# A change to a kernel

A Trainium2 kernel in raw Bass for eight cores. Each change is traced through the code before it is run; then its result is given, and at the end why.

## The inputs

From the reference program:

~~~python
D_MODEL = 1024
BATCH = 2
SEQ = 8192
DEPTH = 1
CHUNK = 64
N_LEFT_CHUNKS = 8
BAND = (N_LEFT_CHUNKS + 1) * CHUNK
MIX_WIDTH = D_MODEL
CONV_WIDTH = MIX_WIDTH // 2
ATTN_WIDTH = MIX_WIDTH - CONV_WIDTH
HEAD_DIM = 64
N_HEADS = ATTN_WIDTH // HEAD_DIM
CONV_KERNEL = 31
MAX_REL = 128
D_FF = 2816
FFN_CONV_KERNEL = 3
IN_COLS = 2 * CONV_WIDTH + 3 * ATTN_WIDTH
EPS = 1e-6
NEG_INF = -1e30
kernel_name = "chunk_causal_conformer_hybrid_block"
def setup_inputs(seed: int = 0) -> dict:
    key = jax.random.key(seed)
    ks = jax.random.split(key, 20)
    L = DEPTH
    nrm = jax.random.normal
    f32 = jnp.float32
    return {
        "x": nrm(ks[0], (BATCH, SEQ, D_MODEL), f32),
        "norm_mix_pre": 1.0 + 0.05 * nrm(ks[1], (L, D_MODEL), f32),
        "w_in": nrm(ks[2], (L, D_MODEL, IN_COLS), f32) * D_MODEL ** -0.5,
        "conv_dw_w": nrm(ks[3], (L, CONV_KERNEL, CONV_WIDTH), f32) * CONV_KERNEL ** -0.5,
        "conv_dw_b": 0.01 * nrm(ks[4], (L, CONV_WIDTH), f32),
        "conv_ln_g": 1.0 + 0.05 * nrm(ks[5], (L, CONV_WIDTH), f32),
        "conv_ln_b": 0.01 * nrm(ks[6], (L, CONV_WIDTH), f32),
        "rel_bias": 0.5 * nrm(ks[7], (L, N_HEADS, 2 * MAX_REL + 1), f32),
        "w_out": nrm(ks[8], (L, MIX_WIDTH, D_MODEL), f32) * MIX_WIDTH ** -0.5,
        "norm_mix_post": 1.0 + 0.05 * nrm(ks[9], (L, D_MODEL), f32),
        "norm_ffn_pre": 1.0 + 0.05 * nrm(ks[10], (L, D_MODEL), f32),
        "w_up": nrm(ks[11], (L, D_MODEL, 2 * D_FF), f32) * D_MODEL ** -0.5,
        "ffn_dw_w": nrm(ks[12], (L, FFN_CONV_KERNEL, 2 * D_FF), f32) * FFN_CONV_KERNEL ** -0.5,
        "ffn_dw_b": 0.01 * nrm(ks[13], (L, 2 * D_FF), f32),
        "w_down": nrm(ks[14], (L, D_FF, D_MODEL), f32) * D_FF ** -0.5,
        "norm_ffn_post": 1.0 + 0.05 * nrm(ks[15], (L, D_MODEL), f32),
    }
~~~

## The kernel

This version passes the check below. Parts that the changes do not touch are left out, as marked.

~~~python
import itertools
import numpy as np
from contextlib import ExitStack
import concourse.bass as bass
import concourse.mybir as mybir
from concourse.bass_utils import run_bass_kernel_spmd
F32 = mybir.dt.float32
BF16 = mybir.dt.bfloat16
AF = mybir.ActivationFunctionType
ALU = mybir.AluOpType
D = 1024
NT = 21
NQ = 17
OWN = 2048
DFF = 2816
EPS = 1e-6
NB = 53200
NH = 260
NO = 257
QL = 32
class Waiter:
    def __init__(self, eng):
        self.eng = eng
        self.passed = {}
    def wait_ge(self, sem, n):
        if n > 0 and self.passed.get(sem.name, 0) < n:
            self.eng.wait_ge(sem, n)
            self.passed[sem.name] = n
def plan_projections():
    jobs, count, flip = [], {"act": 0, "dve": 0}, 0
    for g, kinds in ((0, "kkkkvvvv"), (1, "kkkkqqqqv"), (2, "kkkkqqqqvvvv")):
        seen = {"k": 0, "q": 0, "v": 0}
        for kind in kinds:
            copies = []
            for _ in range(2 if (g, kind) == (0, "k") else 1):
                eng = ("dve", "act")[flip % 2]
                flip += 1
                count[eng] += 1
                copies.append((eng, count[eng]))
            jobs.append((g, kind, seen[kind], copies))
            seen[kind] += 1
    return jobs, count, flip
STEPS = [(g, hp, pk) for g in range(2, 6) for hp in range(4) for pk in range(5)]
NS = len(STEPS)
NP = NS // 2
PACKS = [[(0, 0, 1), (5, 1, 3)], [(1, 0, 2), (6, 2, 2)], [(2, 0, 3), (7, 3, 1)], [(3, 0, 4)], [(4, 0, 4)]]
NEAR = [(slice(0, 3), 0, 3), (slice(1, 4), 0, 3), (slice(2, 4), 0, 2), (slice(0, 4, 3), 2, 2), (slice(0, 2), 1, 2)]
class Copy:
    def __init__(self, bank, eng, job):
        self.bank, self.eng, self.job, self.n = bank, eng, job, None
VALUES = ((0, 1), (2, 3), (4,), (5, 6, 7), (8, 9))
DVE_JOBS = (18, 20, 23, 25, 28, 30)
CENTERED = {0: [0], 1: [1], 4: [2], 6: [3], 9: [4], 11: [5], 14: [6], 16: [7]}
SCALED = {2: [0, 1], 7: [2, 3], 12: [4, 5], 17: [6, 7]}
TANH = {18: 0, 20: 1, 21: 2, 23: 3, 25: 4, 26: 5, 28: 6, 30: 7}
FIRST_OUT = {35: 0, 36: 1, 37: 2, 38: 3}
SWISH = {19: 0, 21: 1, 22: 2, 24: 3, 26: 4, 27: 5, 29: 6, 31: 7}
Z_STORE = {2: 0, 7: 1, 12: 2, 17: 3}
Z_LOAD = {4: 0, 9: 1, 14: 2, 19: 3}
# ... lines 60 to 73 left out
ORDER = list(range(5, 17)) + [4] + list(range(17, 21)) + [0, 1, 2, 3]
GROUP0 = {0: 0, 1: 4, 2: 5, 3: 9, 4: 13, 5: 17}
def plan_glu():
    out = []
    def block(g, c, h, inside=(), behind=()):
        out.extend([("gate", (g, c, h)), ("sig", (g, c, h))])
        out.extend(inside)
        out.extend([("val", (g, c, h)), ("mul", (g, c, h))])
        out.extend(behind)
    T, Q, U, C, W = [lambda i, k=k: (k, i) for k in ("tile", "square", "norm", "cast", "wqkv")]
# ... lines 84 to 113 left out
GLU = plan_glu()
BLOCK = {}
MIX = {}
# ... lines 117 to 121 left out
N_BLOCK, N_MIX = len(BLOCK), len(MIX)
def tokens(g, h):
    if g == 1:
        return 96, 32
    return (0, 512) if h is None else (256 * h, 256)
E_AT = {3: 0, 5: 1, 7: 2, 11: 3, 13: 4, 15: 5, 17: 6, 19: 7}
HALO_SCORE = {19: 0, 21: 1, 23: 2, 25: 3}
HALO_AV = {21: 0, 23: 1, 25: 2, 27: 3}
SEQ = [(H, j, iv) for H in range(2) for j in range(22) for iv in range(2)]
NRING, PF = 8, 6
def build_program():
    nc = bass.Bass("TRN2", target_bir_lowering=False)
    dr = lambda name, shape, dt=F32, kind="ExternalInput": nc.dram_tensor(name, shape, dt, kind=kind).ap()
    xw = dr("xw", [NT * 128, D])
    flag_d = dr("flag", [128, 1])
    w_glu_d = dr("w_glu", [128, 8 * 1024])
    w_qkv_d = dr("w_qkv", [D, 1536])
# ... lines 139 to 151 left out
    h1s = nc.dram_tensor("h1s", [OWN, D], F32).ap()
    scr1 = nc.dram_tensor("scr1", [4, 128, 8, NH], BF16).ap()
    scr2 = nc.dram_tensor("scr2", [4, 8, 128, NO], F32).ap()
    with ExitStack() as es:
        big = es.enter_context(nc.sbuf_tensor("big", [128, NB], F32))
        PS = es.enter_context(nc.psum_tensor("ps", [128, 8, 512], F32))
        sem = lambda name: es.enter_context(nc.semaphore(name))
        sems = lambda name, n: [sem("%s%d" % (name, i)) for i in range(n)]
        def view(off, shape, dt):
            n = int(np.prod(shape))
            nb = n * (4 if dt == F32 else 2)
            assert off % 4 == 0 and nb % 4 == 0 and off + nb <= NB * 4, (off, nb)
            ap = big[:, off // 4:(off + nb) // 4]
            if dt != F32:
                ap = ap.bitcast(dt)
            if len(shape) == 2:
                ap = ap.rearrange("p (a b) -> p a b", a=shape[0])
            elif len(shape) == 3:
                ap = ap.rearrange("p (a b c) -> p a b c", a=shape[0], b=shape[1])
            return ap
# ... lines 172 to 175 left out
        gbB = view(5120, [1024], F32)
# ... lines 177 to 183 left out
        def newstats(n):
            i = cols[0]
            cols[0] += n
            assert cols[0] <= 448
            return [stat[:, i + k:i + k + 1] for k in range(n)]
# ... lines 189 to 196 left out
        ss2, ms2, rs2 = newstats(NQ), newstats(NQ), newstats(NQ)
        ss3, ms3, rs3 = newstats(NQ), newstats(NQ), newstats(NQ)
        ss4, ms4, rs4 = newstats(17), newstats(17), newstats(16)
        E = view(12288, [8, 4, 128], BF16)
        kT = view(28672, [4, 13 * 128], BF16)
# ... lines 202 to 206 left out
        T = [view(64000 + i * 5120, [20, 16, 8], BF16) for i in range(4)]
        hin = view(84480, [4, 8, NH], BF16)
        conv_outT = view(74240, [4, OWN], BF16)
        attn_outT = view(90752, [4, OWN], BF16)
        attn_h = view(107136, [4, 32], BF16)
        conv_h = view(12264, [4, 2], BF16)
# ... lines 213 to 220 left out
        uT = {2: view(124800, [8, 512], BF16), 1: view(132992, [8, 128], BF16), 0: view(135040, [8, 512], BF16)}
        for i in range(3):
            uT[3 + i] = view(176256 + i * 8192, [8, 512], BF16)
        W_qkv = view(151680, [8, 1536], BF16)
# ... lines 225 to 234 left out
        ones = view(60032, [128], F32)[0:1, :]
        g_row = gbB[0:1, :]
        wst = [view(o, [1024], F32) for o in (84480, 88576, 92672, 96768, 100864, 80384, 143232, 147328)]
        W_out = view(176256, [8, 1024], BF16)
        xt4 = [view(o, [1024], F32) for o in (151680, 155776, 159872, 116352, 120448)]
        h1r4 = [view(o, [1024], F32) for o in (163968, 168064, 172160, 201472)]
        ub4 = [view(108160 + i * 2048, [1024], BF16) for i in range(3)]
        junk4 = view(114304, [1024], BF16)
        u2T = view(12288, [8, 2052], BF16)
        W_down = view(45184, [22, 1024], BF16)
        act_T = view(90240, [22, 1024], BF16)
        wring = [view(135296 + i * 2048, [8, 128], BF16) for i in range(NRING)]
        tA = [view(176256 + i * 4224, [1026], F32) for i in range(3)]
# ... lines 248 to 258 left out
        psb = lambda b: PS[:, b, :]
        psb16 = lambda b: PS[:, b, :].bitcast(BF16)
        two = lambda ap: ap.rearrange("p (a b) -> p a b", a=2)
        group_of = lambda w: 0 if w < 4 else (1 if w == 4 else 2 + (w - 5) // 4)
        def tile_dst(i):
            w = ORDER[i]
            g = group_of(w)
            j = w - GROUP0[g]
            return uT[g][:, :, j * 128:(j + 1) * 128]
# ... lines 268 to 271 left out
        d_xu, d_h1w, d_wup, d_wdown = sems("d_xu", 5), sems("d_h1w", 4), sems("d_wup", NRING), sem("d_wdown")
        d_at = sems("d_at", 4)
# ... lines 274 to 277 left out
        wo_first, wo_mm, tr2, up_mm, dn_mm = sem("wo_first"), sem("wo_mm"), sem("tr2"), sem("up_mm"), sem("dn_mm")
        warmed, sq1, cp1, sig, cpa, expE = sem("warmed"), sem("sq1"), sem("cp1"), sem("sig"), sem("cpa"), sem("expE")
        hexp, csq, lnst, pexp, tanh_s = sem("hexp"), sem("csq"), sem("lnst"), sem("pexp"), sem("tanh_s")
        sq2, sq3, cp2, xs_cp, ta_s, gelu_s, sq4 = sem("sq2"), sem("sq3"), sem("cp2"), sem("xs_cp"), sem("ta_s"), sem("gelu_s"), sem("sq4")
        ones_set, gain_cp, idb, u1, wg_cast, glu = sem("ones_set"), sem("gain_cp"), sem("idb"), sem("u1"), sem("wg_cast"), sem("glu")
        cpd, T_set, far_neg, E_mask, hmul, hrec, hnorm, hcopy = sem("cpd"), sem("T_set"), sem("far_neg"), sem("E_mask"), sem("hmul"), sem("hrec"), sem("hnorm"), sem("hcopy")
        cadd, cbf, var_s, centered, scaled, reord = sem("cadd"), sem("cbf"), sem("var_s"), sem("centered"), sem("scaled"), sem("reord")
        pmul, orec, onorm = sem("pmul"), sem("orec"), sem("onorm")
        gmul2, h1_s, u2_s, tap1, tap0, ffmul, omul, oadd = sem("gmul2"), sem("h1_s"), sem("u2_s"), sem("tap1"), sem("tap0"), sem("ffmul"), sem("omul"), sem("oadd")
        nh1_set, mean1, rstd1, vones, vflag, halved, affine = sem("nh1_set"), sem("mean1"), sem("rstd1"), sem("vones"), sem("vflag"), sem("halved"), sem("affine")
        mean2, rstd2, mean3, rstd3, mean4, rstd4, edge_s = sem("mean2"), sem("rstd2"), sem("mean3"), sem("rstd3"), sem("mean4"), sem("rstd4"), sem("edge_s")
        seq_b, count, flip = plan_projections()
        copies_b = dict(count)
        jobs = plan_attention(count)
        in_kv = {}
        for c in jobs.values():
            in_kv[c.job] = c
        of_copy = {"act": cpa, "dve": cpd}
        job_i = {}
        for g in (3, 4, 5):
            for j in range(4):
                job_i[(g, "v", j)] = len(job_i) + 1
            for c in range(4):
                job_i[(g, "k", c)] = len(job_i) + 1
                job_i[(g, "q", c)] = len(job_i) + 1
        pair = lambda i: 2 * ((i + 1) % 3)
        rows = lambda i: 128 if i else 2
        PU = [PS[:, 3 * i:3 * i + 3, :] for i in range(2)]
        PU2 = [PS[:, 2 * i:2 * i + 2, :] for i in range(3)]
        PD = PS[:, 6:8, :]
        down_bank = lambda tile: 6 if tile % 2 == 0 else 2
        h1w_count = lambda i: 16 * (i // 4 + (1 if i % 4 else 0))
        fill_cols = lambda H: (3, 0, 342) if H == 0 else (2, 2, 512)
        tail_at = {2 * k: NQ + k for k in range(7)}
        multiplied = lambda i: (wo_first, 1) if i == 1 else (wo_mm, max(i, 1))
        def copy_parts(job):
            g, kind, j = job
            if kind == "v":
                return V1[:, slot_of(GROUP0[g] + j), :, 0:64], lambda b: psb(b).rearrange("p (h d) -> p h d", h=8)
            if kind == "k":
                s = slot_of(GROUP0[g]) * 128
                n = 128 if g == 1 else 512
                return kT[:, j, s:s + n], lambda b: psb(b)[:, :n]
            if g == 1:
                return qh[:, j, :], lambda b: psb(b)[:, :QL]
            return qT[g % 2][:, j, :], lambda b: psb(b)[:, :]
        block_bank = {}
        job_bank, halo_bank, hav_bank = {}, {}, {}
# ... lines 326 to 332 left out
            if n in HALO_AV:
                hav_bank[HALO_AV[n]] = next(turn)
        HALO_OUT_BANK = next(turn)
        def b_copy(n, x):
            g, kind, j, _ = seq_b[n - 1]
            if (g, kind) == (0, "k"):
                return (kT[:, j, 0:384], psb(job_bank[n])[:, 128:512]) if x else (kT[:, j, 12 * 128:13 * 128], psb(job_bank[n])[:, 0:128])
            dst, src = copy_parts((g, kind, j))
            return dst, src(job_bank[n])
        def pe_program():
            pe, at = nc.tensor, Waiter(nc.tensor)
            free = {}
            ring = [0]
            def take_bank():
                b = ring[0] % 6
                ring[0] += 1
                if b in free:
                    at.wait_ge(*free[b])
                return b
            def tile_transposes(i):
                ub, pt = ubr[i % 4], psb16(6 + i % 2)
                at.wait_ge(u1, i + 1)
                at.wait_ge(idb, 1)
                at.wait_ge(cp1, i - 1)
                for k in range(8):
                    ins = pe.transpose(out=pt[:, k * 128:(k + 1) * 128], in_=ub[:, k * 128:(k + 1) * 128], identity=ident_b)
                ins.then_inc(tr1, 1)
# ... lines 360 to 382 left out
            for n, (g, kind, j, cs) in enumerate(seq_b, 1):
                at.wait_ge(cp1, tiles_of[g])
                b = take_bank()
                for k in range(8):
                    if kind == "v":
                        ins = pe.matmul(psb(b), lhsT=uT[g][:, k, j * 128:(j + 1) * 128], rhs=W_qkv[:, k, 1024:1536], start=(k == 0), stop=(k == 7))
                    else:
                        lo, N = (96, QL) if (g, kind) == (1, "q") else (0, 128 if g == 1 else 512)
                        col = j * 128 + (512 if kind == "k" else 0)
                        ins = pe.matmul(psb(b)[:, :N], lhsT=W_qkv[:, k, col:col + 128], rhs=uT[g][:, k, lo:lo + N], start=(k == 0), stop=(k == 7))
                ins.then_inc(qkv_mm, 1)
                eng, m = cs[-1]
                free[b] = made[(g, kind, j)] = (of_copy[eng], m)
                if n in HALO_SCORE:
                    hp = HALO_SCORE[n]
                    for key in ((0, "k", hp), (1, "k", hp), (1, "q", hp)):
                        at.wait_ge(*made[key])
                    hb = [take_bank(), take_bank()]
                    for x in range(5):
                        kk = slot_of(4 - x) * 128
                        for hh in range(2):
                            p0 = hh * 64
                            ins = pe.matmul(psb(hb[hh])[:, x * QL:(x + 1) * QL], lhsT=kT[p0:p0 + 64, hp, kk:kk + 128], rhs=qh[p0:p0 + 64, hp, :],
                                            start=(x == 0), stop=(x == 4), skip_group_check=True)
# ... lines 407 to 410 left out
                if n in HALO_AV:
# ... lines 412 to 414 left out
                    at.wait_ge(*made[(1, "v", 0)])
                    at.wait_ge(vflag, 2)
                    at.wait_ge(hmul, 2 * hp + 2)
                    b, px = take_bank(), pT_h[hp % 2]
# ... lines 419 to 431 left out
            def channel_sums(u):
                at.wait_ge(cp1, NT)
                at.wait_ge(cbf, u + 1)
                at.wait_ge(csq, 2 * u + 2)
                for j in range(2):
                    blk = 2 * u + j
                    for bank, src in ((6, cb_ring[u % 3]), (7, csq_ring[u % 3])):
                        ins = pe.matmul(psb(bank)[:, :NO], lhsT=smat, rhs=src[:, j, :], start=(blk == 0), stop=(blk == 31))
                ins.then_inc(sums_mm, 1)
# ... lines 441 to 460 left out
            def take_gen(c):
                if c.bank in held:
                    at.wait_ge(of_copy[held[c.bank].eng], held[c.bank].n)
                else:
                    at.wait_ge(csq, 32)
                held[c.bank] = c
            def job_block(c):
                g, kind, j = c.job
                take_gen(c)
                for k in range(8):
                    if kind == "v":
                        lhs, rhs = uT[g][:, k, j * 128:(j + 1) * 128], W_qkv[:, k, 1024:1536]
                    else:
                        col = j * 128 + (512 if kind == "k" else 0)
                        lhs, rhs = W_qkv[:, k, col:col + 128], uT[g][:, k, 0:512]
                    ins = pe.matmul(psb(c.bank), lhsT=lhs, rhs=rhs, start=(k == 0), stop=(k == 7))
                ins.then_inc(job_mm, 1)
            def kv_ready(g, kind, j):
                if g == 2:
                    at.wait_ge(*made[(g, kind, j)])
                else:
                    c = in_kv[(g, kind, j)]
                    at.wait_ge(of_copy[c.eng], c.n)
            def score(s):
                g, hp, pk = STEPS[s]
                if s < 2:
                    at.wait_ge(csq, 32)
                kv_ready(g, "k", hp)
                kv_ready(g, "q", hp)
                at.wait_ge(pexp, s - 1)
                pp = PS[:, 2 * (s % 2):2 * (s % 2) + 2, :]
                segs = PACKS[pk]
                o = 0
                for x, (j, i0, ni) in enumerate(segs):
                    kk = slot_of(GROUP0[g] - 4 + j) * 128
                    for hh in range(2):
                        p0 = hh * 64
                        ins = pe.matmul(pp[:, hh, o:o + ni * 128], lhsT=kT[p0:p0 + 64, hp, kk:kk + 128], rhs=qT[g % 2][p0:p0 + 64, hp, i0 * 128:(i0 + ni) * 128],
                                        start=(x == 0), stop=(x == len(segs) - 1), skip_group_check=True)
                    o += ni * 128
                ins.then_inc(sc_mm, 1)
# ... lines 502 to 522 left out
            def first_out_quarter(n):
                half = 1 - n // 2
                if n == 0:
                    at.wait_ge(d_wout, 128)
                    at.wait_ge(reord, 12)
                    for c in range(4):
                        at.wait_ge(d_at[c], 64)
                at.wait_ge(of_copy[held[pair(1) + half].eng], held[pair(1) + half].n)
                for k in range(4 * (n % 2), 4 * (n % 2) + 4):
                    src = (conv_outT if k < 4 else attn_outT)[:, k % 4, 0:128]
                    ins = pe.matmul(psb(pair(1) + half), lhsT=src, rhs=W_out[:, k, half * 512:(half + 1) * 512], start=(k == 0), stop=(k == 7))
                if n == 3:
                    ins.then_inc(wo_first, 1)
            score(0)
            score(1)
            job_block(jobs[-1])
            for P in range(NP):
# ... lines 540 to 546 left out
                for x in VALUES[P % 5]:
                    values(10 * (P // 5) + x)
            at.wait_ge(d_wout, 128)
            at.wait_ge(reord, 12)
            at.wait_ge(hcopy, 1)
            def out_tile(i):
                at.wait_ge(gmul2, i - 2)
                if i:
                    for c in range(4):
                        at.wait_ge(d_at[c], 64 * ((i - 1) // 4 + 1))
                m = rows(i)
                for half in range(2):
                    for k in range(8):
                        if i:
                            src = (conv_outT if k < 4 else attn_outT)[:, k % 4, 128 * (i - 1):128 * i]
                        else:
                            src = conv_h[:, k, :] if k < 4 else attn_h[:, k - 4, QL - 2:QL]
                        ins = pe.matmul(psb(pair(i) + half)[0:m, :], lhsT=src, rhs=W_out[:, k, half * 512:(half + 1) * 512], start=(k == 0), stop=(k == 7))
                ins.then_inc(wo_mm, 1)
            def ffn_transposes(i):
                m = rows(i)
                ub, pt = ub4[i % 3][0:m, :], psb16(6 + i % 2)
                if i < 2:
                    at.wait_ge(onorm, 16)
                at.wait_ge(u2_s, i + 1)
                at.wait_ge(cp2, i - 1)
                for k in range(8):
                    ins = pe.transpose(out=pt[:, k * 128:k * 128 + m], in_=ub[:, k * 128:(k + 1) * 128], identity=ident_b[0:m, 0:m])
                ins.then_inc(tr2, 1)
            for t in range(NQ):
                if t >= 6:
                    ffn_transposes(t - 6)
                if t != 1:
                    out_tile(t)
            def up_block(si):
                H, j, iv = SEQ[si]
                nv, m0, mw = fill_cols(H)
                wr = wring[si % NRING]
                at.wait_ge(d_wup[si % NRING], 16 * (si // NRING + 1))
                at.wait_ge(cp2, 9 if H == 0 else 17)
                if H == 0:
                    pu = PU[si % 2]
                    at.wait_ge(ta_s, si - 1)
                else:
                    pu = PU2[(0, 2, 1)[(si - 44) % 3]]
                    at.wait_ge(ta_s, si - 2)
                    if si == 46:
                        at.wait_ge(omul, 8)
                for k, v in [(k, v) for v in range(nv) for k in range(8)] if si < 2 else [(k, v) for k in range(8) for v in range(nv)]:
                    if si < 2 and k == 0:
                        at.wait_ge(gmul2, (15, 15, 16, 16, 17, 17)[3 * si + v])
                    c0 = 1024 * H + m0 + mw * v
                    ins = pe.matmul(pu[:, v, 0:mw], lhsT=wr[:, k, :], rhs=u2T[:, k, c0:c0 + mw], start=(k == 0), stop=(k == 7))
                ins.then_inc(up_mm, 1)
# ... lines 601 to 623 left out
        def act_program():
            act, at = nc.scalar, Waiter(nc.scalar)
            def square1(i):
                at.wait_ge(d_x[i % 8], 16 * (i // 8 + 1))
                at.wait_ge(sq1, i)
                act.activation(out=junk1, in_=xring[i % 8], func=AF.Square, accum_out=ss1[i]).then_inc(sq1, 1)
            def tile_copy(i):
                at.wait_ge(tr1, i + 1)
                act.copy(out=tile_dst(i), in_=psb16(6 + i % 2).rearrange("p (k t) -> p k t", k=8)).then_inc(cp1, 1)
            def sigmoid(what):
                g, c, h = what
                N, n = tokens(g, h)[1], MIX[what]
                at.wait_ge(glu_mm, BLOCK["gate", what])
                at.wait_ge(glu, n - 2)
                act.activation(out=sigr[n % 2][:, :N], in_=psb(block_bank["gate", what])[:, :N], func=AF.Sigmoid).then_inc(sig, 1)
# ... lines 639 to 688 left out
            def copy_out(c):
                dst, src = copy_parts(c.job)
                at.wait_ge(job_mm, job_i[c.job])
                g, kind, _ = c.job
                at.wait_ge(av_mm if kind == "v" else sc_mm, 20 * (g - 3))
                act.copy(out=dst, in_=src(c.bank)).then_inc(cpa, 1)
            def exp_step(s):
                at.wait_ge(sc_mm, s + 1)
                at.wait_ge(av_mm, s - 4)
                act.activation(out=pT_ring[s % 5], in_=PS[:, 2 * (s % 2):2 * (s % 2) + 2, :], func=AF.Exp, scale=0.125).then_inc(pexp, 1)
            def tanh_half(i):
                cc, q = divmod(i, 2)
                at.wait_ge(affine, cc + 1)
                at.wait_ge(scaled, 8)
                at.wait_ge(reord, (0, 0, 1, 3, 4, 6, 7, 9)[i])
                act.activation(out=tanh_b[q], in_=zst[cc].rearrange("p (r n) -> p r n", r=8)[:, 4 * q:4 * q + 4, :], func=AF.Tanh).then_inc(tanh_s, 1)
            for P in range(-1, NP):
                for s in (2 * P + 2, 2 * P + 3):
                    if s < NS:
                        exp_step(s)
                if P == -1:
                    at.wait_ge(var_s, 3)
                    act.activation(out=var, in_=var, func=AF.Ln).then_inc(lnst, 1)
                    at.wait_ge(lnst, 2)
                    act.activation(out=var, in_=var, func=AF.Exp, scale=-0.5).then_inc(lnst, 1)
                if P in jobs and jobs[P].eng == "act":
                    copy_out(jobs[P])
                if P in TANH:
                    tanh_half(TANH[P])
                if P == 30:
                    at.wait_ge(u1, NT)
                    act.dma_start(out=gbA, in_=gvec_d[2:3, :].partition_broadcast(128)).then_inc(d_gain2, 16)
                    act.dma_start(out=gbB, in_=gvec_d[1:2, :].partition_broadcast(128)).then_inc(d_gain2, 16)
            def ffn_copy(i):
                at.wait_ge(tr2, i + 1)
                ptv = psb16(6 + i % 2).rearrange("p (k t) -> p k t", k=8)
                if i >= 1:
                    act.copy(out=u2T[:, :, 2 + 128 * (i - 1):2 + 128 * i], in_=ptv).then_inc(cp2, 1)
                else:
                    act.activation(out=u2T[:, :, 0:2], in_=ptv[:, :, 0:2], func=AF.Identity, scale=flag).then_inc(cp2, 1)
            def square2(i):
                m = rows(i)
                at.wait_ge(*multiplied(i))
                at.wait_ge(sq3, i - 2)
                at.wait_ge(sq2, i)
                act.activation(out=two(junk4[0:m, :]), in_=PS[0:m, pair(i):pair(i) + 2, :], func=AF.Square, accum_out=ss2[i][0:m, :]).then_inc(sq2, 1)
            def square3(i):
                m = rows(i)
                at.wait_ge(h1_s, i + 1)
                at.wait_ge(sq2, min(i + 3, NQ))
                at.wait_ge(sq3, i)
                act.activation(out=junk4[0:m, :], in_=h1r4[i % 4][0:m, :], func=AF.Square, accum_out=ss3[i][0:m, :]).then_inc(sq3, 1)
            def out_step(t):
                if 0 <= t - 7 < NQ:
                    ffn_copy(t - 7)
                if 0 <= t - 1 < NQ - 1:
                    square2(t - 1)
                if 0 <= t - 3 < NQ:
                    square3(t - 3)
# ... lines 748 to 750 left out
            def gelu(si):
                H, j, iv = SEQ[si]
                at.wait_ge(tap0, si + 1)
                if si == 0:
                    at.wait_ge(wo_mm, NQ - 1)
                if si == 16:
                    at.wait_ge(tr2, NQ)
                    at.wait_ge(h1_s, NQ)
                    at.wait_ge(sq3, NQ)
                act.activation(out=act_T[:, j, :], in_=tA[si % 3][:, 2:1026], func=AF.Gelu_apprx_tanh).then_inc(gelu_s, 1)
            def square4(tile):
                at.wait_ge(dn_mm, 2 * tile + 2)
                at.wait_ge(sq4, tile)
                if tile == 0:
                    at.wait_ge(d_h1w[1], h1w_count(13))
                    at.wait_ge(u2_s, NQ)
                act.activation(out=junkF, in_=PS[:, down_bank(tile):down_bank(tile) + 2, :].rearrange("p a b -> p (a b)"), func=AF.Square, accum_out=ss4[tile]).then_inc(sq4, 1)
# ... lines 768 to 802 left out
        def dve_program():
            dve, at = nc.vector, Waiter(nc.vector)
            def normalise1(i):
                at.wait_ge(rstd1, i + 1)
                at.wait_ge(gain_cp, 1)
                at.wait_ge(tr1, i - 3)
                dve.scalar_tensor_tensor(out=ubr[i % 4], in0=xring[i % 8], scalar=rs1[i], in1=gbA, op0=ALU.mult, op1=ALU.mult).then_inc(u1, 1)
            def glu_mul(what):
                g, c, h = what
                (lo, N), n = tokens(g, h), MIX[what]
                n0 = 0 if g == 1 else 4 + 64 * (g - 2) + lo // 8
                at.wait_ge(sig, n)
                at.wait_ge(glu_mm, BLOCK["val", what])
                dve.tensor_tensor(out=hglu[:, c, :, n0:n0 + N // 8], in0=psb(block_bank["val", what])[:, :N].rearrange("p (n s) -> p s n", s=8),
                                  in1=sigr[n % 2][:, :N].rearrange("p (n s) -> p s n", s=8), op=ALU.mult).then_inc(glu, 1)
# ... lines 818 to 830 left out
            def build_T(k):
                if k < 4:
                    at.wait_ge(d_taps, 48)
                    at.wait_ge(wg_cast, 8)
                else:
                    at.wait_ge(conv_mm, 2 * (k - 4) + 2)
                dve.tensor_tensor(out=T[k % 4], in0=wsh[:, k * 20:(k + 1) * 20, :].unsqueeze(2).to_broadcast([128, 20, 16, 8]),
                                  in1=mexp.unsqueeze(1).to_broadcast([128, 20, 16, 8]), op=ALU.mult).then_inc(T_set, 1)
# ... lines 839 to 889 left out
            def center(q):
                z = cf[q // 2][:, 4 * (q % 2):4 * (q % 2) + 4, :]
                dve.tensor_tensor(out=z, in0=z, in1=mean.unsqueeze(1).to_broadcast([128, 4, NO]), op=ALU.subtract).then_inc(centered, 1)
            def scale(q):
                z = cf[q // 2][:, 4 * (q % 2):4 * (q % 2) + 4, :]
                at.wait_ge(lnst, 3)
                at.wait_ge(centered, q + 1)
                dve.tensor_tensor(out=z, in0=z, in1=var.unsqueeze(1).to_broadcast([128, 4, NO]), op=ALU.mult).then_inc(scaled, 1)
            def swish(i):
                cc, q = divmod(i, 2)
                cv = conv_outT[:, cc, :].rearrange("p (n r) -> p n r", r=8)[:, :, 4 * q:4 * q + 4]
                th = tanh_b[q].rearrange("p r n -> p n r")
                y = zst[cc].rearrange("p (r n) -> p n r", r=8)[:, :, 4 * q:4 * q + 4]
                at.wait_ge(tanh_s, i + 1)
                dve.scalar_tensor_tensor(out=cv, in0=th[:, 1:NO, :], scalar=1.0, in1=y[:, 1:NO, :], op0=ALU.add, op1=ALU.mult).then_inc(reord, 1)
                if q:
                    dve.scalar_tensor_tensor(out=conv_h[:, cc, :].unsqueeze(1), in0=th[:, 0:1, 2:4], scalar=1.0, in1=y[:, 0:1, 2:4], op0=ALU.add,
                                             op1=ALU.mult).then_inc(reord, 1)
            def copy_out(c):
                dst, src = copy_parts(c.job)
                at.wait_ge(job_mm, job_i[c.job])
                g, kind, _ = c.job
                at.wait_ge(av_mm if kind == "v" else sc_mm, 20 * (g - 3))
                dve.tensor_copy(out=dst, in_=src(c.bank)).then_inc(cpd, 1)
            def out_norm(s):
                g, hp, pk = STEPS[s]
                ov = PS[:, 6:8, 0:260].rearrange("p h (n d) -> p h n d", n=4)
                rd = rden.rearrange("p (h n) -> p h n", h=2).unsqueeze(3)
                n = 4 * (g - 2) + hp
                at.wait_ge(av_mm, s + 1)
                at.wait_ge(onorm, n)
                dve.reciprocal(out=rd, in_=ov[:, :, :, 64:65]).then_inc(orec, 1)
                at.wait_ge(orec, n + 1)
                at.wait_ge(d_at[hp], 64 * (g - 2))
                dve.tensor_tensor(out=attn_tok[:, :, 2 * hp * 64:(2 * hp + 2) * 64].rearrange("p n (h d) -> p h n d", h=2), in0=ov[:, :, :, 0:64],
                                  in1=rd.to_broadcast([128, 2, 4, 64]), op=ALU.mult).then_inc(onorm, 1)
            at.wait_ge(cadd, 16)
            at.wait_ge(expE, 8)
            for P in range(-1, NP):
# ... lines 929 to 936 left out
                for s in (2 * P + 2, 2 * P + 3):
                    if s < NS:
# ... lines 939 to 942 left out
                        pb = pb[:, :, blocks_of, :]
                        dve.tensor_tensor(out=pb, in0=pb, in1=E[:, 2 * hp:2 * hp + 2, e0:e0 + ne, :], op=ALU.mult).then_inc(pmul, 1)
                if P in jobs and jobs[P].eng == "dve":
                    copy_out(jobs[P])
            out_norm(NS - 1)
            def gain_mul(i):
                m = rows(i)
                at.wait_ge(sq2, i + 1)
                at.wait_ge(d_gain2, 32)
                if i >= 5:
                    at.wait_ge(d_h1w[i % 4], h1w_count(i - 4))
                at.wait_ge(sq3, i - 3)
                at.wait_ge(u2_s, i - 3)
                dve.tensor_tensor(out=two(h1r4[i % 4][0:m, :]), in0=PS[0:m, pair(i):pair(i) + 2, :], in1=two(gbB[0:m, :]), op=ALU.mult).then_inc(gmul2, 1)
            def add_x(i):
                m = rows(i)
                h1 = h1r4[i % 4][0:m, :]
                at.wait_ge(rstd2, i + 1)
                at.wait_ge(gmul2, i + 1)
                at.wait_ge(d_xu[i % 5], 16 * (i // 5 + 1))
                dve.scalar_tensor_tensor(out=h1, in0=h1, scalar=rs2[i][0:m, :], in1=xt4[i % 5][0:m, :], op0=ALU.mult, op1=ALU.add).then_inc(h1_s, 1)
            def normalise2(i):
                m = rows(i)
                at.wait_ge(rstd3, i + 1)
                at.wait_ge(tr2, i - 2)
                dve.scalar_tensor_tensor(out=ub4[i % 3][0:m, :], in0=h1r4[i % 4][0:m, :], scalar=rs3[i][0:m, :], in1=gbA[0:m, :],
                                         op0=ALU.mult, op1=ALU.mult).then_inc(u2_s, 1)
            def out_step(t):
                if 0 <= t - 1 < NQ - 1:
                    gain_mul(t - 1)
                if 0 <= t - 2 < NQ:
                    add_x(t - 2)
                if 0 <= t - 4 < NQ:
                    normalise2(t - 4)
# ... lines 977 to 979 left out
            def ff_mul(si):
                H, j, iv = SEQ[si]
                at.wait_ge(gelu_s, 22 * H + j + 1)
                at.wait_ge(tap0, si + 1)
                dve.tensor_tensor(out=act_T[:, j, :], in0=act_T[:, j, :], in1=tA[si % 3][:, 2:1026], op=ALU.mult).then_inc(ffmul, 1)
# ... lines 985 to 1028 left out
        def pool_program():
            pool, at = nc.gpsimd, Waiter(nc.gpsimd)
            def rstd(ss, ms, rs, squares, means, done, i, m=128):
                at.wait_ge(squares, i + 1)
                pool.tensor_scalar(out=ms[i][0:m, :], in0=ss[i][0:m, :], scalar1=1.0 / D, scalar2=EPS, op0=ALU.mult, op1=ALU.add).then_inc(means, 1)
                at.wait_ge(nh1_set, 1)
                at.wait_ge(means, i + 1)
                pool.tensor_tensor(out=rs[i][0:m, :], in0=ms[i][0:m, :], in1=nh1[0:m, :], op=ALU.pow).then_inc(done, 1)
            pool.memset(nh1, -0.5).then_inc(nh1_set, 1)
            for kind, what in GLU:
                if kind == "square":
                    rstd(ss1, ms1, rs1, sq1, mean1, rstd1, what)
                elif kind == "wqkv":
                    pool.dma_start(out=W_qkv[:, what, :], in_=w_qkv_v[:, what, :]).then_inc(d_wqkv, 16)
                elif kind == "taps":
                    pool.dma_start(out=wsh, in_=wsh_d.rearrange("p (a b) -> p a b", b=8)).then_inc(d_taps, 16)
                    pool.dma_start(out=mexp, in_=mexp_d.rearrange("p (a b) -> p a b", b=8)).then_inc(d_taps, 16)
                    pool.dma_start(out=smat, in_=smat_d).then_inc(d_taps, 16)
            at.wait_ge(d_const, 64)
            pool.tensor_scalar(out=nfar, in0=cfar, scalar1=-1.0, scalar2=None, op0=ALU.mult).then_inc(far_neg, 1)
            at.wait_ge(u1, NT)
            at.wait_ge(tr1, NT)
            at.wait_ge(glu, N_MIX)
            pool.memset(V1[:, :, :, 64:65], 1.0).then_inc(vones, 1)
            at.wait_ge(d_const, 64)
            at.wait_ge(vones, 1)
            for a, b in ((0, 4), (12, 13)):
                pool.tensor_scalar(out=V1[:, a:b, :, 64:65], in0=V1[:, a:b, :, 64:65], scalar1=flag, scalar2=1e-30,
                                   op0=ALU.mult, op1=ALU.max).then_inc(vflag, 1)
            at.wait_ge(glu_mm, N_BLOCK)
            pool.memset(E[:, :, 0:4:3, :], 1.0).then_inc(E_mask, 1)
            at.wait_ge(E_mask, 1)
            pool.memset(E[0:64, :, 0:4:3, 64:128], 0.0).then_inc(E_mask, 1)
            pool.tensor_scalar(out=half_ln, in0=cvt[:, 32:40], scalar1=0.5, scalar2=None, op0=ALU.mult).then_inc(halved, 1)
            at.wait_ge(av_mm, 20)
            at.wait_ge(vflag, 2)
            pool.memset(V1[:, 0:4, :, 64:65], 1.0).then_inc(vones, 1)
            at.wait_ge(halved, 1)
            for cc in range(4):
                at.wait_ge(d_zld[cc], 16)
                pool.tensor_scalar(out=zst[cc], in0=zst[cc], scalar1=half_ln[:, cc:cc + 1], scalar2=half_ln[:, 4 + cc:5 + cc], op0=ALU.mult, op1=ALU.add).then_inc(affine, 1)
            at.wait_ge(job_mm, 24)
            for k in range(8):
                pool.dma_start(out=W_out[:, k, :], in_=w_out_v[:, k, :]).then_inc(d_wout, 16)
            def out_step(t):
                if 0 <= t - 1 < NQ - 1:
                    rstd(ss2, ms2, rs2, sq2, mean2, rstd2, t - 1, rows(t - 1))
                if 0 <= t - 3 < NQ:
                    rstd(ss3, ms3, rs3, sq3, mean3, rstd3, t - 3, rows(t - 3))
            def load_wup(si):
                H, j, iv = SEQ[si]
                cbk = (22 + j) if iv else j
                at.wait_ge(up_mm, si - NRING + 1)
                pool.dma_start(out=wring[si % NRING], in_=w_up_v[:, :, cbk * 128:(cbk + 1) * 128]).then_inc(d_wup[si % NRING], 16)
# ... lines 1083 to 1115 left out
        def sp_program():
            sp, at = nc.sync, Waiter(nc.sync)
            def load_x(i):
                w = ORDER[i]
                at.wait_ge(u1, i - 7)
                sp.dma_start(out=xring[i % 8], in_=xw[w * 128:(w + 1) * 128, :]).then_inc(d_x[i % 8], 16)
            def load_wg(i):
                sp.dma_start(out=wst[i], in_=w_glu_d[:, i * 1024:(i + 1) * 1024]).then_inc(d_wg[i], 16)
# ... lines 1124 to 1143 left out
            def transpose_out(q):
                g, c = 2 + q // 4, q % 4
                at.wait_ge(onorm, q + 1)
                for n in range(4):
                    sp.dma_start_transpose(out=attn_outT[:, c, 512 * (g - 2) + 128 * n:512 * (g - 2) + 128 * (n + 1)],
                                           in_=attn_tok[:, n, c * 128:(c + 1) * 128]).then_inc(d_at[c], 16)
            for P in range(NP):
                if P >= 3 and P % 5 == 3:
# ... lines 1152 to 1154 left out
                if P in Z_STORE:
                    cc = Z_STORE[P]
                    at.wait_ge(scaled, 2 * cc + 2)
                    sp.dma_start(out=scr2[cc].rearrange("b q n -> q b n"), in_=cf[cc]).then_inc(d_zst[cc], 16)
                if P in Z_LOAD:
                    cc = Z_LOAD[P]
                    at.wait_ge(d_zst[cc], 16)
                    sp.dma_start(out=zst[cc].rearrange("p (r n) -> p r n", r=8), in_=scr2[cc].rearrange("b (c r) n -> (b c) r n", r=8)).then_inc(d_zld[cc], 16)
            def load_x2(i):
                m = rows(i)
                src = xw[640 + 128 * (i - 1):640 + 128 * i, :] if i else xw[638:640, :]
                at.wait_ge(h1_s, i - 4)
                sp.dma_start(out=xt4[i % 5][0:m, :], in_=src).then_inc(d_xu[i % 5], 16)
            def store_h1(i):
                at.wait_ge(h1_s, i + 1)
                sp.dma_start(out=h1s[(i - 1) * 128:i * 128, :], in_=h1r4[i % 4]).then_inc(d_h1w[i % 4], 16)
            at.wait_ge(job_mm, 36)
            load_x2(0)
            load_x2(1)
            at.wait_ge(reord, 12)
            transpose_out(15)
            for t in range(NQ + 7):
                if t + 2 < NQ:
                    load_x2(t + 2)
                if 1 <= t - 2 < NQ:
                    store_h1(t - 2)
            at.wait_ge(h1_s, NQ)
            for tile in range(16):
                at.wait_ge(oadd, tile - 1)
                at.wait_ge(d_h1w[(tile + 1) % 4], h1w_count(tile + 1))
                sp.dma_start(out=h1f[tile % 2], in_=h1s[tile * 128:(tile + 1) * 128, :]).then_inc(d_h1r[tile % 2], 16)
                if tile < 15:
                    at.wait_ge(oadd, tile + 1)
                    sp.dma_start(out=out_d[tile * 128:(tile + 1) * 128, :], in_=ot[tile % 2]).then_inc(d_out[tile % 2], 16)
            at.wait_ge(oadd, 16)
            sp.dma_start(out=out_d[15 * 128:16 * 128, 0:512], in_=ot[1][:, 0:512]).then_inc(d_outl[0], 16)
            at.wait_ge(d_out[0], 16 * 8)
            at.wait_ge(d_out[1], 16 * 7)
# ... lines 1193 to 1200 left out
_CACHE = {}
# ... lines 1202 to 1242 left out
        lo = s - 640
# ... lines 1244 to 1260 left out
~~~

## The check

Each version is built for the chip and then run in the instruction-level simulator with its race detector on. The run must end, and the outputs must be finite and agree with the reference within bounds. A version can fail by a data race, a semaphore race, a deadlock, NaN or inf, wrong values, a read of memory that it has not written, or a refusal by the build. The simulator fills memory that was never written with NaN and refuses most reads of bytes that still belong to an earlier tile.

## Change 1, to the kernel above

~~~diff
--- before.py
+++ after.py
@@ -129,6 +129,7 @@
 HALO_AV = {21: 0, 23: 1, 25: 2, 27: 3}
 SEQ = [(H, j, iv) for H in range(2) for j in range(22) for iv in range(2)]
 NRING, PF = 8, 6
+HALO = 1
 def build_program():
     nc = bass.Bass("TRN2", target_bir_lowering=False)
     dr = lambda name, shape, dt=F32, kind="ExternalInput": nc.dram_tensor(name, shape, dt, kind=kind).ap()
@@ -238,6 +239,7 @@
         W_out = view(176256, [8, 1024], BF16)
         xt4 = [view(o, [1024], F32) for o in (151680, 155776, 159872, 116352, 120448)]
         h1r4 = [view(o, [1024], F32) for o in (163968, 168064, 172160, 201472)]
+        halo_raw = h1r4[2][0:2, :]
         ub4 = [view(108160 + i * 2048, [1024], BF16) for i in range(3)]
         junk4 = view(114304, [1024], BF16)
         u2T = view(12288, [8, 2052], BF16)
@@ -283,8 +285,8 @@
         cpd, T_set, far_neg, E_mask, hmul, hrec, hnorm, hcopy = sem("cpd"), sem("T_set"), sem("far_neg"), sem("E_mask"), sem("hmul"), sem("hrec"), sem("hnorm"), sem("hcopy")
         cadd, cbf, var_s, centered, scaled, reord = sem("cadd"), sem("cbf"), sem("var_s"), sem("centered"), sem("scaled"), sem("reord")
         pmul, orec, onorm = sem("pmul"), sem("orec"), sem("onorm")
-        gmul2, h1_s, u2_s, tap1, tap0, ffmul, omul, oadd = sem("gmul2"), sem("h1_s"), sem("u2_s"), sem("tap1"), sem("tap0"), sem("ffmul"), sem("omul"), sem("oadd")
-        nh1_set, mean1, rstd1, vones, vflag, halved, affine = sem("nh1_set"), sem("mean1"), sem("rstd1"), sem("vones"), sem("vflag"), sem("halved"), sem("affine")
+        hraw, gmul2, h1_s, u2_s, tap1, tap0, ffmul, omul, oadd = sem("hraw"), sem("gmul2"), sem("h1_s"), sem("u2_s"), sem("tap1"), sem("tap0"), sem("ffmul"), sem("omul"), sem("oadd")
+        kzero, nh1_set, mean1, rstd1, vones, vflag, halved, affine = sem("kzero"), sem("nh1_set"), sem("mean1"), sem("rstd1"), sem("vones"), sem("vflag"), sem("halved"), sem("affine")
         mean2, rstd2, mean3, rstd3, mean4, rstd4, edge_s = sem("mean2"), sem("rstd2"), sem("mean3"), sem("rstd3"), sem("mean4"), sem("rstd4"), sem("edge_s")
         seq_b, count, flip = plan_projections()
         copies_b = dict(count)
@@ -300,16 +302,17 @@
             for c in range(4):
                 job_i[(g, "k", c)] = len(job_i) + 1
                 job_i[(g, "q", c)] = len(job_i) + 1
-        pair = lambda i: 2 * ((i + 1) % 3)
-        rows = lambda i: 128 if i else 2
+        pair = lambda i: (4, 2)[i] if i < 2 else 2 * ((i + 1) % 3)
+        rows = lambda i: 2 if i == HALO else 128
+        tile_at = lambda i: (1, 0)[i] if i < 2 else i
         PU = [PS[:, 3 * i:3 * i + 3, :] for i in range(2)]
         PU2 = [PS[:, 2 * i:2 * i + 2, :] for i in range(3)]
         PD = PS[:, 6:8, :]
         down_bank = lambda tile: 6 if tile % 2 == 0 else 2
-        h1w_count = lambda i: 16 * (i // 4 + (1 if i % 4 else 0))
+        h1w_count = lambda i: 16 * (i // 4 + (0 if i % 4 == HALO else 1))
         fill_cols = lambda H: (3, 0, 342) if H == 0 else (2, 2, 512)
         tail_at = {2 * k: NQ + k for k in range(7)}
-        multiplied = lambda i: (wo_first, 1) if i == 1 else (wo_mm, max(i, 1))
+        multiplied = lambda i: (wo_mm, i) if i else (wo_first, 1)
         def copy_parts(job):
             g, kind, j = job
             if kind == "v":
@@ -336,7 +339,7 @@
         def b_copy(n, x):
             g, kind, j, _ = seq_b[n - 1]
             if (g, kind) == (0, "k"):
-                return (kT[:, j, 0:384], psb(job_bank[n])[:, 128:512]) if x else (kT[:, j, 12 * 128:13 * 128], psb(job_bank[n])[:, 0:128])
+                return (kT[:, j, 0:384], psb(job_bank[n])[:, 128:512]) if x else (kT[:, j, 12 * 128 + 64:13 * 128], psb(job_bank[n])[:, 64:128])
             dst, src = copy_parts((g, kind, j))
             return dst, src(job_bank[n])
         def pe_program():
@@ -387,9 +390,9 @@
                     if kind == "v":
                         ins = pe.matmul(psb(b), lhsT=uT[g][:, k, j * 128:(j + 1) * 128], rhs=W_qkv[:, k, 1024:1536], start=(k == 0), stop=(k == 7))
                     else:
-                        lo, N = (96, QL) if (g, kind) == (1, "q") else (0, 128 if g == 1 else 512)
+                        lo, N = (96, QL) if (g, kind) == (1, "q") else (64 if g == 0 else 0, (448, 128, 512)[g])
                         col = j * 128 + (512 if kind == "k" else 0)
-                        ins = pe.matmul(psb(b)[:, :N], lhsT=W_qkv[:, k, col:col + 128], rhs=uT[g][:, k, lo:lo + N], start=(k == 0), stop=(k == 7))
+                        ins = pe.matmul(psb(b)[:, lo % 96:lo % 96 + N], lhsT=W_qkv[:, k, col:col + 128], rhs=uT[g][:, k, lo:lo + N], start=(k == 0), stop=(k == 7))
                 ins.then_inc(qkv_mm, 1)
                 eng, m = cs[-1]
                 free[b] = made[(g, kind, j)] = (of_copy[eng], m)
@@ -397,6 +400,7 @@
                     hp = HALO_SCORE[n]
                     for key in ((0, "k", hp), (1, "k", hp), (1, "q", hp)):
                         at.wait_ge(*made[key])
+                    at.wait_ge(kzero, 1)
                     hb = [take_bank(), take_bank()]
                     for x in range(5):
                         kk = slot_of(4 - x) * 128
@@ -527,10 +531,10 @@
                     at.wait_ge(reord, 12)
                     for c in range(4):
                         at.wait_ge(d_at[c], 64)
-                at.wait_ge(of_copy[held[pair(1) + half].eng], held[pair(1) + half].n)
+                at.wait_ge(of_copy[held[pair(0) + half].eng], held[pair(0) + half].n)
                 for k in range(4 * (n % 2), 4 * (n % 2) + 4):
                     src = (conv_outT if k < 4 else attn_outT)[:, k % 4, 0:128]
-                    ins = pe.matmul(psb(pair(1) + half), lhsT=src, rhs=W_out[:, k, half * 512:(half + 1) * 512], start=(k == 0), stop=(k == 7))
+                    ins = pe.matmul(psb(pair(0) + half), lhsT=src, rhs=W_out[:, k, half * 512:(half + 1) * 512], start=(k == 0), stop=(k == 7))
                 if n == 3:
                     ins.then_inc(wo_first, 1)
             score(0)
@@ -550,18 +554,19 @@
             at.wait_ge(reord, 12)
             at.wait_ge(hcopy, 1)
             def out_tile(i):
-                at.wait_ge(gmul2, i - 2)
-                if i:
-                    for c in range(4):
-                        at.wait_ge(d_at[c], 64 * ((i - 1) // 4 + 1))
-                m = rows(i)
+                at.wait_ge(gmul2, 2 if i == 3 else i - 2)
+                for c in range(4):
+                    at.wait_ge(d_at[c], 64 * ((i - 1) // 4 + 1))
                 for half in range(2):
                     for k in range(8):
-                        if i:
-                            src = (conv_outT if k < 4 else attn_outT)[:, k % 4, 128 * (i - 1):128 * i]
-                        else:
-                            src = conv_h[:, k, :] if k < 4 else attn_h[:, k - 4, QL - 2:QL]
-                        ins = pe.matmul(psb(pair(i) + half)[0:m, :], lhsT=src, rhs=W_out[:, k, half * 512:(half + 1) * 512], start=(k == 0), stop=(k == 7))
+                        src = (conv_outT if k < 4 else attn_outT)[:, k % 4, 128 * (i - 1):128 * i]
+                        ins = pe.matmul(psb(pair(i) + half), lhsT=src, rhs=W_out[:, k, half * 512:(half + 1) * 512], start=(k == 0), stop=(k == 7))
+                ins.then_inc(wo_mm, 1)
+            def halo_tile():
+                for k in range(8):
+                    src = conv_h[:, k, :] if k < 4 else attn_h[:, k - 4, QL - 2:QL]
+                    for j in range(4):
+                        ins = pe.matmul(PS[32 * j:32 * j + 2, pair(HALO), 0:256], lhsT=src, rhs=W_out[:, k, j * 256:(j + 1) * 256], start=(k == 0), stop=(k == 7))
                 ins.then_inc(wo_mm, 1)
             def ffn_transposes(i):
                 m = rows(i)
@@ -576,7 +581,9 @@
             for t in range(NQ):
                 if t >= 6:
                     ffn_transposes(t - 6)
-                if t != 1:
+                if t == HALO:
+                    halo_tile()
+                elif t:
                     out_tile(t)
             def up_block(si):
                 H, j, iv = SEQ[si]
@@ -722,16 +729,17 @@
             def ffn_copy(i):
                 at.wait_ge(tr2, i + 1)
                 ptv = psb16(6 + i % 2).rearrange("p (k t) -> p k t", k=8)
-                if i >= 1:
-                    act.copy(out=u2T[:, :, 2 + 128 * (i - 1):2 + 128 * i], in_=ptv).then_inc(cp2, 1)
+                if i != HALO:
+                    act.copy(out=u2T[:, :, 2 + 128 * (tile_at(i) - 1):2 + 128 * tile_at(i)], in_=ptv).then_inc(cp2, 1)
                 else:
                     act.activation(out=u2T[:, :, 0:2], in_=ptv[:, :, 0:2], func=AF.Identity, scale=flag).then_inc(cp2, 1)
             def square2(i):
                 m = rows(i)
-                at.wait_ge(*multiplied(i))
+                at.wait_ge(*((hraw, 4) if i == HALO else multiplied(i)))
                 at.wait_ge(sq3, i - 2)
                 at.wait_ge(sq2, i)
-                act.activation(out=two(junk4[0:m, :]), in_=PS[0:m, pair(i):pair(i) + 2, :], func=AF.Square, accum_out=ss2[i][0:m, :]).then_inc(sq2, 1)
+                src = two(halo_raw) if i == HALO else PS[:, pair(i):pair(i) + 2, :]
+                act.activation(out=two(junk4[0:m, :]), in_=src, func=AF.Square, accum_out=ss2[i][0:m, :]).then_inc(sq2, 1)
             def square3(i):
                 m = rows(i)
                 at.wait_ge(h1_s, i + 1)
@@ -947,13 +955,18 @@
             out_norm(NS - 1)
             def gain_mul(i):
                 m = rows(i)
+                if i == HALO:
+                    at.wait_ge(wo_mm, 1)
+                    for j in range(4):
+                        dve.tensor_copy(out=halo_raw[:, j * 256:(j + 1) * 256], in_=PS[32 * j:32 * j + 2, pair(HALO), 0:256]).then_inc(hraw, 1)
                 at.wait_ge(sq2, i + 1)
                 at.wait_ge(d_gain2, 32)
-                if i >= 5:
+                if i >= 4:
                     at.wait_ge(d_h1w[i % 4], h1w_count(i - 4))
                 at.wait_ge(sq3, i - 3)
                 at.wait_ge(u2_s, i - 3)
-                dve.tensor_tensor(out=two(h1r4[i % 4][0:m, :]), in0=PS[0:m, pair(i):pair(i) + 2, :], in1=two(gbB[0:m, :]), op=ALU.mult).then_inc(gmul2, 1)
+                src = two(halo_raw) if i == HALO else PS[:, pair(i):pair(i) + 2, :]
+                dve.tensor_tensor(out=two(h1r4[i % 4][0:m, :]), in0=src, in1=two(gbB[0:m, :]), op=ALU.mult).then_inc(gmul2, 1)
             def add_x(i):
                 m = rows(i)
                 h1 = h1r4[i % 4][0:m, :]
@@ -1049,6 +1062,7 @@
             at.wait_ge(u1, NT)
             at.wait_ge(tr1, NT)
             at.wait_ge(glu, N_MIX)
+            pool.memset(kT[:, :, 12 * 128:12 * 128 + 64], 0.0).then_inc(kzero, 1)
             pool.memset(V1[:, :, :, 64:65], 1.0).then_inc(vones, 1)
             at.wait_ge(d_const, 64)
             at.wait_ge(vones, 1)
@@ -1162,12 +1176,12 @@
                     sp.dma_start(out=zst[cc].rearrange("p (r n) -> p r n", r=8), in_=scr2[cc].rearrange("b (c r) n -> (b c) r n", r=8)).then_inc(d_zld[cc], 16)
             def load_x2(i):
                 m = rows(i)
-                src = xw[640 + 128 * (i - 1):640 + 128 * i, :] if i else xw[638:640, :]
+                src = xw[638:640, :] if i == HALO else xw[640 + 128 * (tile_at(i) - 1):640 + 128 * tile_at(i), :]
                 at.wait_ge(h1_s, i - 4)
                 sp.dma_start(out=xt4[i % 5][0:m, :], in_=src).then_inc(d_xu[i % 5], 16)
             def store_h1(i):
                 at.wait_ge(h1_s, i + 1)
-                sp.dma_start(out=h1s[(i - 1) * 128:i * 128, :], in_=h1r4[i % 4]).then_inc(d_h1w[i % 4], 16)
+                sp.dma_start(out=h1s[(tile_at(i) - 1) * 128:tile_at(i) * 128, :], in_=h1r4[i % 4]).then_inc(d_h1w[i % 4], 16)
             at.wait_ge(job_mm, 36)
             load_x2(0)
             load_x2(1)
@@ -1176,12 +1190,13 @@
             for t in range(NQ + 7):
                 if t + 2 < NQ:
                     load_x2(t + 2)
-                if 1 <= t - 2 < NQ:
+                if 0 <= t - 2 < NQ and t - 2 != HALO:
                     store_h1(t - 2)
             at.wait_ge(h1_s, NQ)
             for tile in range(16):
                 at.wait_ge(oadd, tile - 1)
-                at.wait_ge(d_h1w[(tile + 1) % 4], h1w_count(tile + 1))
+                i = tile + 1 if tile else 0
+                at.wait_ge(d_h1w[i % 4], h1w_count(i))
                 sp.dma_start(out=h1f[tile % 2], in_=h1s[tile * 128:(tile + 1) * 128, :]).then_inc(d_h1r[tile % 2], 16)
                 if tile < 15:
                     at.wait_ge(oadd, tile + 1)
~~~

### Trace

1. Hunks in order.
 - `HALO = 1`, and `halo_raw = h1r4[2][0:2, :]`: an alias of two partitions of ring slot 2.
 - New semaphores `hraw` and `kzero`.
 - `pair`, `rows`, `tile_at`, `h1w_count`, `multiplied`: the 2-row tile moves from index 0 to 1.
 - `b_copy` and the projection matmul: group 0 K covers tokens 64..511 only.
 - The halo score gains a wait on `kzero`.
 - `first_out_quarter` uses `pair(0)`; `out_tile` loses its halo branch; `halo_tile` writes bank 2 at partitions 0, 32, 64, 96.
 - `ffn_copy`, `square2`, `gain_mul`: new indices, plus four PSUM copies into `halo_raw`.
 - Pool: memset of kT columns 1536..1599. SP: loads, stores and reload follow `tile_at`.

2. Banks. `pair` gives 0→4, 1→2, 2→0, 3→2, 4→4, 5→0, 16→4. `first_out_quarter` used `pair(1)`=4 before and uses `pair(0)`=4 now, so its wait on `held[...]` names the same banks 4 and 5. `halo_tile` uses bank 2, where index 0 went before. Bank 2 was last a score bank, and the last values step precedes this on PE; the body of `values` is partly left out. No later score writes it, and the halo now comes no earlier in PE order than `out_tile(0)` did.

3. Bank reuse. `out_tile(2)` writes banks 0 and 1 with no gmul2 wait, as before. `out_tile(3)` writes bank 2, last read by the hraw copies. It waits for gmul2 at 2, which is `gain_mul(1)`. That waits for sq2 at 2, and `square2(1)` waits for hraw at 4. All four copies are therefore complete. `out_tile(4)` waits for 2 and needs `gain_mul(0)`; `out_tile(5)` waits for 3 and needs `gain_mul(2)`; `out_tile(16)` waits for 14 and needs `gain_mul(13)`. All are covered.

4. Accumulation in `halo_tile`. Four groups are interleaved in bank 2, each with `start=(k == 0)`. Could one start clear another's bits? The Trainium skill's PSUM page says the cleared region is the bank times the quadrants written; outputs 32j..32j+1 lie in four different quadrants, so the groups are independent. Each reads 256 columns of W_out; j=3 covers 768..1023. Column positions 0/32/64/96 are legal by the TensorE page, and K is a full 128 rows. Different column tiles may share a bank. Operand shapes: lhsT [128,2], rhs [128,256], out [2,256]. They agree.

5. The copies. `dve.tensor_copy(out=halo_raw[:, j * 256:(j + 1) * 256], in_=PS[32 * j:32 * j + 2, pair(HALO), 0:256])` takes one fp32 PSUM input and moves to partition 0, with starts on quadrant boundaries. It waits for wo_mm at 1, which is `halo_tile`'s increment on its last matmul; matmuls complete in order. The bytes 172160..176255 lie within W_qkv's 151680..176255; PE's projections precede wo_mm, so the old readers are done.

6. Counts. wo_mm: halo 1, tile 2 gives 2, tile 16 gives 16; `multiplied(i)` is (wo_mm, i), and gelu's `NQ - 1` is 16. For index 0 it is wo_first. These fit.

7. Cycle question. DVE at t=2 runs `gain_mul(1)`: wo_mm, copies, then sq2 at 2. ACT at t=2 runs `square2(1)`: hraw at 4. PE reaches `halo_tile` with no wait on either. The copies stand before the sq2 wait, so the chain resolves. `gain_mul(0)` before it needs sq2 at 1, from wo_first only.

8. Read of `halo_raw` on DVE. `gain_mul(1)` reads what its own engine wrote; sq2 at 2 implies hraw at 4. The read-after-write is thus through a semaphore.

9. Overwrite of `halo_raw`. `gain_mul(2)` writes h1r4[2]. Is it after both readers? `square2(1)`: sq2 at 3 covers it. `gain_mul(1)`'s read: the waits are sq2 at 3, d_gain2, sq3 at −1, u2_s at −1, none of which contains gmul2 at 2. Only queue order covers it, with `add_x(0)` between the two. This is a write after a read on one engine. The PSUM page calls the VectorE queue strict FIFO, and the Vector page says the next op starts after the pipe empties, or earlier when not held; its measured same-engine hazard is a read after a write. In-order streaming has the earlier op's reads ahead of the later op's writes, with a whole op between. The kernel does elsewhere wait for such pairs (`at.wait_ge(u2_s, i - 3)`, `at.wait_ge(onorm, n)`), so a strict detector could object. This stays a residual risk.

10. h1r4 stores. Slot 0 stores 0, 4, 8, 12, 16; slot 1 stores 5, 9, 13; slots 2 and 3 store four each. `h1w_count`: 0→16, 1→0, 2→16, 4→32, 5→16, 13→48, 16→80. `gain_mul(4)` waits for slot 0 at 16, new with `i >= 4`; `gain_mul(5)` waits for 0, right since index 1 is not stored. Slot 1 of `square4` waits for 48, its full total. Reload: tile 0 uses i=0 and waits for 16 on slot 0; tile 1 i=2 waits for 16; tile 15 i=16 waits for 80. Can store 4 meet the 16 early? It follows `gain_mul(4)`, which itself waits for 16. Closed.

11. DRAM ranges. `tile_at(0)`=1: load 640..767, store rows 0..127. Index 1 loads 638..639. `u2T` columns: index 0 fills 2..129, index 1 fills 0..1, index 8 fills up to 1025. H=0 needs cp2 at 9, indices 0..8, and columns up to 1025 are there.

12. Transposes. Index 1 has m=2 and writes bank 7, columns k*128..k*128+1; the ACT copy reads `ptv[:, :, 0:2]`. Even bf16 runs on 4-byte boundaries satisfy the PSUM page's transpose rule. Both indices 0 and 1 still wait for onorm at 16.

13. xt4[0] now takes 128 partitions at 151680, all inside W_qkv; SP waits for job_mm at 36, the number of entries in `job_i`. h1r4[0] full height is likewise after wo_first.

14. Group 0 K. `lo`=64, N=448 writes bank columns 64..511. The copies read 64:128 into 1600..1663 and 128:512 into 0..383: all written. For (1,"q"), 96 % 96 = 0 keeps `[:, :32]`; g=2 gives 0 and 512.

15. Columns 1536..1599 of kT: written by the Pool memset, disjoint from the copies. PE waits for kzero at 1 before the first halo score. Pool reaches it after u1, tr1 and glu, none needing a halo score. Is an older reader of those bytes still active? They lie at 28672 onward; the layout there is partly left out, and V1's memset runs next under the same three waits. No fault follows from a printed line.

16. Are tokens 0..63 of tile 0 truly unused? Halo queries are tokens 96..127 of tile 4, in its second chunk. Eight chunks back begins at tile 0 token 64. Zero keys give finite exponentials, and E is 0.0 at rows 0:64, columns 64:128. The result is unchanged as far as the lines show.

17. Weighing. Counts, banks, ranges and cycles close. The riskiest new access is the use of h1r4[2] as scratch: `square2(1)` is closed by `at.wait_ge(sq2, i + 1)` in `gain_mul(2)`, while `gain_mul(1)`'s own read rests on FIFO order on VectorE. A race report there is the leading alternative, the column-tiled matmuls the next. The forecast is a pass.

Verdict before the run: it passes the check (chance of passing: 66 in 100).

### Result

The version failed with a data race.

~~~text
RaceCondition: Single-core race (core 0)
WRITE(big) without proper synchronization with prior op READ(big) which is DVE instruction #285, but this WRITE is only synchronized with DVE instructions through #284.
Prior Instruction I-7916 : DVE TensorTensor out=[dt.float32@big_set+42016:[[53200, 2], [1, 1024]]] in=[dt.float32@big_set+43040:[[53200, 2], [1, 1024]], dt.float32@big_set+1280:[[53200, 2], [1, 1024]]] op=AluOpType.mult  update:S[gmul2]++1
Current Instruction I-7922 : DVE TensorTensor out=[dt.float32@big_set+43040:[[53200, 128], [1, 1024]]] in=[dt.float32@ps_set:[[4096, 128], [1, 1024]], dt.float32@big_set+1280:[[53200, 128], [1, 1024]]] op=AluOpType.mult  update:S[gmul2]++1
~~~

## Trying a fix

Step 9 found this fault. Element 43040 is `h1r4[2]`: `gain_mul(1)` (#285) reads it as `halo_raw`, and `gain_mul(2)` rewrites it, synchronized only through #284, likely the last `hraw` copy. The repair supplies a wait for `gmul2` at 2.

~~~diff
--- before.py
+++ after.py
@@ -966,4 +966,6 @@
                 at.wait_ge(sq3, i - 3)
                 at.wait_ge(u2_s, i - 3)
+                if i == HALO + 1:
+                    at.wait_ge(gmul2, i)
                 src = two(halo_raw) if i == HALO else PS[:, pair(i):pair(i) + 2, :]
                 dve.tensor_tensor(out=two(h1r4[i % 4][0:m, :]), in0=src, in1=two(gbB[0:m, :]), op=ALU.mult).then_inc(gmul2, 1)
~~~

`gain_mul(2)` now waits for the second `gmul2` increment, which #285 posts when its read of `halo_raw` is complete. That instruction precedes the wait on the same engine and needs nothing later, so no cycle arises, and no count changes. The remaining risk is a second fault behind the first, in the slot counts of `d_h1w` or in a left-out line that assumes the old tile order. A pass is likely. Chance of passing: 85 in 100.

The patched version passed the check.

The run confirms that the pair reported was the only fault this check met; the patched version was not run on a chip. The wait cures it: `gain_mul(2)` no longer starts before `gain_mul(1)` completes. The scratch and the column-tiled matmuls stay. A `gmul2` wait at 2 in `out_tile(2)` would also order the pair, through `square2(2)`, but would hold PE back as well.

## Why change 1 failed

The deciding rule comes from the first message: program order on VectorE does not count as synchronisation, so a write after a read on that engine needs an explicit drain between them or a wait, made directly or through other engines, that reaches the reader: by its own increment or by that of a later VectorE compute instruction, since the message counts instructions "through #284". In the passing kernel `gain_mul(2)` was the first DVE use of slot 2 in the out steps, so no such reader existed.

On a chip, probably only the checker objects: the Trainium skill's PSUM page calls the VectorE queue strict FIFO, and a whole op lies between. The stale data that its Vector page measures come from reads after writes; this write after a read was not run on a chip.

The trace in hindsight. Step 9 described the pair truly: "Only queue order covers it, with `add_x(0)` between the two." The false step was to keep this as a residual risk and not count it as a fault, although it had listed the kernel's own same-engine waits and noted that "a strict detector could object".

The printed code showed the convention. `add_x` waits for `gmul2` before reading what the same engine wrote, and `out_norm` waits for `onorm` at n before rewriting `rden`, which its own earlier multiply read: a write after a read on one engine, guarded by a semaphore. Counting what `add_x(0)` waits for, 1 and not 2, showed the gap.

Step 17 then made a race report there the leading alternative and still forecast a pass. Step 3's "as before" for banks 0 and 1 closed on the passing code instead of a line; the pass of the patched version does not contradict it, and it showed no second fault.

To carry over. When a ring slot is borrowed as scratch, find the slot's next writer and require a semaphore wait, or for a reader on the writer's own engine an explicit drain, that covers the scratch's readers, even when both run on VectorE; an op that merely stands between them does not order the pair for this detector. Without such a drain, its waits, or the writer's, must reach the reader, directly or through other engines.
